# A change to a kernel

A Trainium2 kernel in raw Bass. Each change is traced through the code before it is run; then its result is given, and at the end why.

## The inputs

From the reference program:

~~~python
D_MODEL = 1024
BATCH = 1
SEQ = 512
DEPTH = 2
GRID_W = 64
CTX_LEN = 256
N_MIXERS = 2
RET_HEADS = 4
RET_QK_DIM = D_MODEL // RET_HEADS
RET_V_DIM = 2 * D_MODEL // RET_HEADS
RET_CHUNK = 128
ROPE_BASE = 10000.0
NA_HEADS = 16
NA_HEAD_DIM = D_MODEL // NA_HEADS
NA_MAX_KH = 8
NA_KW = 16
FFN_DIM = 2816
CONV_W = 3
NORM_EPS = 1e-6
kernel_name = "hybrid_retention_natten_convffn_dit"
_drawn_inputs = setup_inputs
def setup_inputs(seed: int = 0) -> dict:
    key = jax.random.key(seed)
    ks = jax.random.split(key, 24)
    f32 = jnp.float32
    n_ret = (DEPTH + 1) // 2
    n_na = DEPTH // 2
    kh = min(NA_MAX_KH, SEQ // GRID_W)
    nrm = lambda k, shape, fan_in: jax.random.normal(k, shape, f32) * fan_in ** -0.5
    hk = RET_HEADS * RET_QK_DIM
    hv = RET_HEADS * RET_V_DIM
    dlog0 = jnp.asarray(np.log(-np.log(1.0 - 2.0 ** (-5.0 - np.arange(RET_HEADS)))).astype(np.float32))
    return {
        "x": jax.random.normal(ks[0], (BATCH, SEQ, D_MODEL), f32),
        "c": jax.random.normal(ks[1], (BATCH, D_MODEL), f32),
        "ctx": jax.random.normal(ks[2], (BATCH, CTX_LEN, D_MODEL), f32),
        "c_ctx": jax.random.normal(ks[3], (D_MODEL,), f32),
        "ada_w": nrm(ks[4], (DEPTH, D_MODEL, 6 * D_MODEL), D_MODEL),
        "ada_b": 0.02 * jax.random.normal(ks[5], (DEPTH, 6 * D_MODEL), f32),
        "norm1_w": 1.0 + 0.02 * jax.random.normal(ks[6], (DEPTH, D_MODEL), f32),
        "norm2_w": 1.0 + 0.02 * jax.random.normal(ks[7], (DEPTH, D_MODEL), f32),
        "ret_w_in": nrm(ks[8], (n_ret, D_MODEL, 2 * hk + 2 * hv), D_MODEL),
        "ret_decay_fwd": dlog0[None] + 0.01 * jax.random.normal(ks[9], (n_ret, RET_HEADS), f32),
        "ret_decay_bwd": dlog0[None] + 0.01 * jax.random.normal(ks[10], (n_ret, RET_HEADS), f32),
        "ret_w_out": nrm(ks[11], (n_ret, hv, D_MODEL), hv),
        "na_w_qkv": nrm(ks[12], (n_na, D_MODEL, 3 * D_MODEL), D_MODEL),
        "na_rpb": 0.02 * jax.random.normal(ks[13], (n_na, NA_HEADS, 2 * kh - 1, 2 * NA_KW - 1), f32),
        "na_w_out": nrm(ks[14], (n_na, D_MODEL, D_MODEL), D_MODEL),
        "ffn_w_up": nrm(ks[15], (DEPTH, D_MODEL, 2 * FFN_DIM), D_MODEL),
        "ffn_conv_w": nrm(ks[16], (DEPTH, CONV_W, 2 * FFN_DIM), CONV_W),
        "ffn_conv_b": 0.02 * jax.random.normal(ks[17], (DEPTH, 2 * FFN_DIM), f32),
        "ffn_w_down": nrm(ks[18], (DEPTH, FFN_DIM, D_MODEL), FFN_DIM),
        "final_norm_w": 1.0 + 0.02 * jax.random.normal(ks[19], (D_MODEL,), f32),
    }
def setup_inputs(seed=0):
    import zlib
    import numpy as np
    out = dict(_drawn_inputs(seed))
    spreads = {}
    factors = {'norm1_w': 2.852,
     'norm2_w': 3.109,
     'na_rpb': 49.229,
     'ffn_conv_b': 3.662,
     'final_norm_w': 7.915}
    for name, (base, spread) in spreads.items():
        noise = np.random.default_rng([zlib.crc32(name.encode()), seed]).standard_normal(out[name].shape)
        drawn = base * np.exp(spread * noise) if base else spread * noise
        out[name] = __import__('jax').numpy.asarray(drawn.astype(out[name].dtype))
    for name, factor in factors.items():
        out[name] = (out[name] * factor).astype(out[name].dtype)
    return out
~~~

## The kernel

This version passes the check below. Parts that the changes do not touch are left out, as marked.

~~~python
from contextlib import ExitStack, contextmanager
import numpy as np
import concourse.bass as bass
from concourse import mybir
F32 = mybir.dt.float32
F32R = mybir.dt.float32r
ALU = mybir.AluOpType
ACT = mybir.ActivationFunctionType
P = 128
D = 1024
KC = D // P
LAT, CTX = 512, 256
TOK = LAT + CTX
# ... lines 14 to 16 left out
VC = RV // P
# ... lines 18 to 34 left out
SMALL = (("cond", 16), ("norm_w", 40), ("ada_b", 96), ("dlog", 8), ("cos_r", 8), ("sin_r", 8),
         ("cos_c", 64), ("sin_c", 64), ("conv", 2 * FC * 8), ("ident", P))
# ... lines 37 to 56 left out
    for (t, base, n), (_, k) in zip(was, steps):
# ... lines 58 to 66 left out
        before = self.taken[i].now()
# ... lines 68 to 78 left out
def backbone(nc, x_in, weights, ada_first, ada, cond_rows, small_in, bias_in, masks_in, park, out):
    ctx = ExitStack()
    with ctx:
        def sem(name):
            return ctx.enter_context(nc.semaphore(name))
        def sb(name, shape, dt=F32, stack=ctx):
            return stack.enter_context(nc.sbuf_tensor(name, shape, dt))
# ... lines 86 to 89 left out
        h_hi = sb("h_hi", [P, KC, TOK], F32R)
        h_lo = sb("h_lo", [P, KC, TOK], F32R)
        raw = [sb(f"raw{i}", [P, D]) for i in range(2)]
        w_hi = [sb(f"w_hi{i}", [P, D], F32R) for i in range(2)]
# ... lines 94 to 101 left out
        S = [sb(f"scratch{i}", [P, 1024 if i == 3 else 896]) for i in range(4)]
# ... lines 103 to 113 left out
        ident = cols["ident"]
# ... lines 115 to 152 left out
        o_ps = ctx.enter_context(nc.psum_tensor("o_ps", [P, VC, LAT], F32))
        sums = o_ps[:, 3, 0:2 * TT]
        spread = o_ps[:, 0:2, :].rearrange("p a t -> p (a t)")
        shifts = [o_ps[:, n % 2, 2 * n:2 * n + 2] for n in range(len(PE_SHIFTS))]
# ... lines 157 to 171 left out
        norm_t, h_hi_done, h_lo_done = sem("norm_t"), sem("h_hi_done"), sem("h_lo_done")
# ... lines 173 to 191 left out
        def value_groups(first):
            a0 = [(4 + j, acc[0][:, j * LAT:(j + 1) * LAT]) for j in range(2)]
            if not first:
                return a0, [], [(t, o_ps[:, t, :]) for t in range(4)]
            return a0, [(j, acc[1][:, j * LAT:(j + 1) * LAT]) for j in range(2)], [(t, o_ps[:, t, :]) for t in (2, 3)]
# ... lines 197 to 249 left out
            load_rel(0, 1)
            pool.wait_ge(masks_loaded, 16)
            pool.wait_ge(set_up, 2 + len(zeros))
            pool.wait_ge(rel_in, rels.up(32))
            make_bias(0)
            make_bias(1)
            with turns(pool, NP - 1, [(rels, 32), (biases, 6), (taken, 8)]) as c:
                pool.wait_ge(bias_done, biases.now())
                load_rel(c + 1, 0)
                load_rel(c + 1, 1)
                pool.wait_ge(rel_in, rels.up(32))
                for hh in range(2):
                    pool.wait_ge(s_taken, taken.up(4) + 1)
                    make_bias(hh)
            pool.wait_ge(npv_done, 2 * NP)
            pool.wait_ge(parked, 16)
            pool.dma_start(x[:, 0:4, 0:LAT], park[:, 0:4, :]).then_inc(x_back[0], 16)
            pool.dma_start(x[:, 4:KC, 0:LAT], park[:, 4:KC, :]).then_inc(x_back[1], 16)
        @block.tensor
        def _(pe):
            A = AccLine()
            chunk, diags = Tally(), Tally()
            squares_added, h_split, p_split, gates_split, act_split = (Tally() for _ in range(5))
            v_split, qk_split = Tally(), Tally()
            slot = [0]
            out_at, out_w, out_tiles = [0], [None], {}
            def open_acc():
                i, _, before, _ = A.next()
                if before is not None:
                    pe.wait_ge(acc_taken[i], before)
                return acc[i]
            def open_at(i):
                _, _, before, _ = A.next_at(i)
                if before is not None:
                    pe.wait_ge(acc_taken[i], before)
                return acc[i]
            def next_chunk():
                pe.wait_ge(lo_split, chunk.up())
                i = slot[0]
                slot[0] = 1 - i
                return w_hi[i], w_lo[i]
            def product(tile, w, blocks, hi, lo, parts, ready=None):
                last = len(blocks) - 1
                for n, b in enumerate(blocks):
                    if ready is not None:
                        ready(n)
                    for m, (wt, mv) in enumerate(((w[0], hi), (w[0], lo), (w[1], hi))):
                        for c0, cn, _ in parts:
                            mm = nc.tensor.matmul(tile[:, c0:c0 + cn], wt[:, b * P:(b + 1) * P], mv[:, n, c0:c0 + cn],
                                                  start=(n == 0 and m == 0), stop=(n == last and m == 2))
                mm.then_inc(acc_full, 1)
            def project(hi, lo, parts, ready=None):
                w = next_chunk()
                product(open_acc(), w, range(KC), hi, lo, parts, ready)
            def start():
                pe.wait_ge(set_up, 1)
                token_sums(KC, TOK)
                spread_roots(PARTS)
                pe.wait_ge(cond_done, 1)
                shift_row(1)
                shift_row(2)
            def shift_row(k):
                n = PE_SHIFTS.index(k)
                pe.wait_ge(ada_start_in[k], 16)
                if n == 0:
                    pe.wait_ge(spread_copied, 1)
                elif n > 1:
                    pe.wait_ge(shift_taken, n - 1)
                for j in range(KC):
                    mm = nc.tensor.matmul(shifts[n], ada_start[k][:, 1, j * P:(j + 1) * P], silu_c[:, j, :],
                                          start=(j == 0), stop=(j == KC - 1))
                mm.then_inc(shift_made, 1)
            def token_sums(n, width):
                pe.wait_ge(sq_added, squares_added.up(n))
                for t in range(width // P):
                    mm = nc.tensor.matmul(sums[:, 2 * t:2 * t + 2], ss[:, t * P:(t + 1) * P], ones[:, 0:2], start=True, stop=True)
                mm.then_inc(sums_done, 1)
            def spread_roots(parts):
                pe.wait_ge(roots_ready, diags.up())
                for t in range((parts[-1][0] + parts[-1][1]) // P):
# ... lines 330 to 341 stand in the diff
                                          start=False, stop=(t == width // P - 1))
                mm.then_inc(sums_done, 1)
            def project_two(parts, ready, tiles=None):
                jobs = []
                for j in range(2):
                    w = next_chunk()
                    jobs.append((open_acc() if tiles is None else open_at(tiles[j]), w))
                for n in range(KC):
                    ready(n)
                    for tile, w in jobs:
                        for m, (wt, mv) in enumerate(((w[0], h_hi), (w[0], h_lo), (w[1], h_hi))):
                            for c0, cn, _ in parts:
                                mm = nc.tensor.matmul(tile[:, c0:c0 + cn], wt[:, n * P:(n + 1) * P], mv[:, n, c0:c0 + cn],
                                                      start=(n == 0 and m == 0), stop=(n == KC - 1 and m == 2))
                        if n == KC - 1:
                            mm.then_inc(acc_full, 1)
            def h_ready(first):
                return lambda n: pe.wait_ge(h_lo_done, first + n + 1)
            def head_front(first):
                if first:
                    ready = h_ready(h_split.now())
                    h_split.up(KC)
                    token_values(True, ready)
                for _ in range(4):
                    project(h_hi, h_lo, PARTS)
                if not first:
                    out_projection()
                    token_values(False, None)
            def token_values(first, ready):
                groups = value_groups(first)
                open_at(0)
                if first:
                    open_at(1)
                for s in range(4):
                    wh, wl = next_chunk()
                    for d in range(2):
                        k, last = 2 * s + d, s == 3 and d == 1
                        if ready is not None:
                            ready(k)
                        for group, full in zip(groups, (acc_full, acc_full, v_full)):
                            for t, tile in group:
                                for m, (hs, ws) in enumerate(((h_hi, wh), (h_lo, wh), (h_hi, wl))):
                                    mm = nc.tensor.matmul(tile, hs[:, k, t * P:(t + 1) * P], ws[:, d * RV:(d + 1) * RV],
                                                          start=(k == 0 and m == 0), stop=(last and m == 2))
                            if last and group:
                                mm.then_inc(full, 1)
                        if first and k == 4:
                            shift_row(PE_SHIFTS[4])
                    if s < 3:
                        mm.then_inc(v_used, 1)
                    if first and s < 2:
                        shift_row(PE_SHIFTS[2 + s])
            def scores(i):
                _, _, before, _ = A.next_at(1)
                if i == 0:
                    pe.wait_ge(acc_taken[1], before)
                    pe.wait_ge(qk_lo_done, qk_split.up(4))
                elif i > 1:
                    pe.wait_ge(acc_taken[1], before - 1)
                for k0, q0, qn, c0, _, _, _ in BLOCKS[i]:
                    tile = score_place(i, c0, qn)
                    for d in range(2):
                        for m, (kt, q_left) in enumerate(((qk_hi, qk_hi), (qk_hi, qk_lo), (qk_lo, qk_hi))):
                            mm = nc.tensor.matmul(tile, kt[:, d, k0:k0 + P], q_left[:, 2 + d, q0:q0 + qn],
                                                  start=(d == 0 and m == 0), stop=(d == 1 and m == 2))
                mm.then_inc(acc_full, 1)
            def values(i):
                context = i == 6
                pe.wait_ge(p_lo_done, p_split.up())
                for vc in range(VC):
                    tile = acc[0][:, vc * CTX:(vc + 1) * CTX] if context else o_ps[:, vc, :]
                    for n, (_, _, qn, p0, _, _, t) in enumerate(BLOCKS[i]):
                        c0 = t * RV + vc * P
                        for m, (vt, pt) in enumerate(((vg_hi, p_hi), (vg_hi, p_lo), (vg_lo, p_hi))):
                            mm = nc.tensor.matmul(tile, vt[:, c0:c0 + P], pt[i % 2][:, p0:p0 + qn],
                                                  start=((context or i == 0) and n == 0 and m == 0),
                                                  stop=(i >= 5 and n == len(BLOCKS[i]) - 1 and m == 2))
                mm.then_inc(acc_full if context else pv_done, 1)
            def project_at(i, ready=None):
                w = next_chunk()
                product(open_at(i), w, range(KC), h_hi, h_lo, PARTS, ready)
# ... lines 423 to 465 left out
            def ffn(parts):
                ready = h_ready(h_split.now())
                first = True
                for size in GROUPS:
# ... lines 470 to 475 left out
                    with turns(pe, size - first, A.steps(2) + [(chunk, 2)]):
                        project(h_hi, h_lo, parts)
                        project(h_hi, h_lo, parts)
# ... lines 479 to 507 left out
            def block_scores(i):
                hh, a = divmod(i, QB)
                pe.wait_ge(s_taken, s_left.now() + max(i, 1))
                tile = o_ps[:, 1 + i % 2, :]
# ... lines 512 to 517 left out
            def turn_probs(i):
# ... lines 519 to 521 left out
                for t in range(TILES[a][1] + 2):
                    mm = nc.tensor.transpose(tile[:, t * P:(t + 1) * P], prob[a][:, t * P:(t + 1) * P], ident)
                mm.then_inc(acc_full, 1)
            def pair_values(hh):
# ... lines 526 to 528 left out
                for n, t in enumerate((4, 5, 0, 1, 2, 3)):
                    a0, a1 = (0, QB) if t >= 4 else (max(0, t - 1), min(QB, t + 2))
                    for m, (vt, pt) in enumerate(((nv_hi, pt_hi), (nv_hi, pt_lo), (nv_lo, pt_hi))):
                        mm = nc.tensor.matmul(o_ps[:, 0, a0 * P:a1 * P], vt[:, t, hh, :], pt[:, t, a0 * P:a1 * P],
# ... lines 533 to 547 left out
            def values_or_keys():
                w = next_chunk()
                return open_at(1), w, PARTS, acc_full, h_hi, h_lo
            def queries():
                if q_left.began():
                    pe.wait_ge(q_taken, q_left.now())
                q_left.up()
                return o_ps[:, 3, :], next_chunk(), LATENT, q_full, h_hi, h_lo
            def out_tile(m):
                if m == 2:
                    A.next_at(1)
                    return o_ps[:, 3, :]
                if m in (1, 4):
                    A.next_at(m // 4 ^ 1)
                    return acc[m // 4 ^ 1][:, LAT:]
                return open_at(1 if m in (0, 5, 7) else 0)[:, 0:LAT]
            def outputs(count):
                for b in range(out_at[0], out_at[0] + count):
                    m, n = OUT_ORDER[b]
                    if b % KC == 0:
                        out_w[0] = next_chunk()
                    if n == 0:
                        out_tiles[m] = out_tile(m)
                    w, c = out_w[0], b % KC * P
                    for p, (wt, mv) in enumerate(((w[0], no_hi), (w[0], no_lo), (w[1], no_hi))):
                        mm = nc.tensor.matmul(out_tiles[m], wt[:, c:c + P], mv[:, n, :], start=(n == 0 and p == 0),
                                              stop=(n == NP - 1 and p == 2))
                    if n == NP - 1:
                        mm.then_inc(acc_full, 1)
                    elif b % KC == KC - 1:
                        mm.then_inc(out_used, 1)
                out_at[0] += count
            def turn_pair_values():
                tile = open_at(0)
                for t in range(TT):
                    mm = nc.tensor.transpose(tile[:, t * P:(t + 1) * P], S[2][:, t * P:(t + 1) * P], ident)
                mm.then_inc(acc_full, 1)
            def pair(following):
                pe.wait_ge(acc_taken[1], A.taken[1].now())
                pe.wait_ge(q_taken, q_left.now())
                block_scores(0)
                block_scores(1)
                if following:
                    v = values_or_keys()
                    part(v, 0, 4)
                else:
                    outputs(4)
                for i in range(8):
                    if i + 2 < 8:
                        block_scores(i + 2)
                    if i == 4:
                        pair_values(0)
                    turn_probs(i)
                    if following:
                        if i < 2:
                            part(v, 4 + 2 * i, 6 + 2 * i)
                        elif i == 2:
                            k = values_or_keys()
                            part(k, 0, 2)
                        elif i < 6:
                            part(k, 2 * (i - 2), 2 * (i - 1))
                        elif i == 6:
                            q = queries()
                            part(q, 0, 3)
                        else:
                            part(q, 3, 8)
                    else:
                        if i == 1:
                            pe.wait_ge(no_taken, NP)
                        outputs(3 if i == 6 else 2)
                pair_values(1)
                s_left.up(8)
                pairs_done.up()
                if following:
                    turn_pair_values()
                else:
                    outputs(NP - 1)
                    pe.wait_ge(no_taken, NP + 1)
                    outputs(4 + 4 * NP)
            start()
            head_front(True)
            head_attention(True)
            steps = [(chunk, 16), (diags, 1), (squares_added, VC), (p_split, 7), (v_split, 4), (qk_split, 4), (gates_split, VC)]
            with turns(pe, RH - 1, A.steps_at(*HEAD_A) + steps):
                head_front(False)
# ... lines 633 to 642 stand in the diff
            turn_pair_values()
            pair(True)
            steps = [(chunk, 6), (s_left, 16), (probs_ready, 16), (pairs_done, 2), (q_left, 2)]
            with turns(pe, (NP - 2) // 2, A.steps_at(18, 4) + steps):
                for _ in range(2):
                    pair(True)
# ... lines 649 to 657 stand in the diff
            A = AccLine()
            raws, slot = [Tally(), Tally()], [0]
            roots = Tally()
            squares_added, normed, dists, ropes, p_split, value_steps, o_left = (Tally() for _ in range(7))
            gated_chunks, gates_split, convs, products, decays = Tally(), Tally(), Tally(), Tally(), Tally()
            v_chunks, v_ends = Tally(), Tally()
            def split():
                i = slot[0]
                slot[0] = 1 - i
                act.wait_ge(raw_in[i], raws[i].up(16))
                nc.scalar.activation(w_hi[i][:, :], raw[i][:, :], ACT.Copy).then_inc(hi_split, 1)
            def wait_full():
                i, full, _, after = A.next()
                act.wait_ge(acc_full, full)
                return i, acc[i]
            def wait_after():
                i, full, _, after = A.next()
                act.wait_ge(acc_full, full)
                return i, after
            def squares(src, n, width, loaded=None):
                for k in range(n):
                    if loaded is not None and k % 2 == 0:
                        act.wait_ge(loaded[k // 2], 16)
                    if k >= 2:
                        act.wait_ge(sq_added, squares_added.now() + k - 1)
                    nc.scalar.activation(S[k % 2][:, 0:width], src[:, k, 0:width], ACT.Square).then_inc(sq_done, 1)
                squares_added.up(n)
            def root(n, width):
                nc.scalar.activation(nothing[:, :], ones[:, 0:1], ACT.Sqrt)
                act.wait_ge(sums_done, roots.up())
                t = width // P
                nc.scalar.activation(rms[:, 0:t], sums[:, 0:2 * t].rearrange("p (t c) -> p t c", c=2)[:, :, 0],
                                     ACT.Sqrt, bias=EPS, scale=1.0 / n).then_inc(root_done, 1)
            def x_final():
                act.wait_ge(acc_taken[0], A.taken[0].now())
                act.wait_ge(acc_taken[1], A.taken[1].now())
            def final_square(i, after, m0, j, width, place=None):
                act.wait_ge(acc_taken[i], after)
                act.wait_ge(sq_added, squares_added.up() - 2)
                xm = x[:, bass.ds(m0 + j, 1), 0:width].rearrange("p a t -> p (a t)")
                nc.scalar.activation(S[j % 2 if place is None else place][:, 0:width], xm, ACT.Square)\
                  .then_inc(sq_done, 1)
            def start_norm():
                act.wait_ge(spread_done, 1)
                nc.scalar.activation(ss[:, :], spread[:, 0:TOK], ACT.Copy).then_inc(spread_copied, 1)
                nc.scalar.activation(logs[:, :, 0:2], cols["dlog"].rearrange("p (h c) -> p h c", c=2), ACT.Exp)\
                  .then_inc(logs_done, 1)
                split()
                for k in range(KC):
                    act.wait_ge(norm_t, normed.up())
                    if k >= 2:
                        act.wait_ge(h_lo_done, k - 1)
                    for c0, cn, c in PARTS:
                        ins = nc.scalar.activation(S[k % 2][:, c0:c0 + cn], S[2 + k % 2][:, c0:c0 + cn], ACT.Identity,
                                                   scale=norm_a[:, k, c:c + 1], bias=mod[:, 0, k, c:c + 1])
                    ins.then_inc(h_made, 1)
                    act.wait_ge(h_made, k + 1)
                    nc.scalar.activation(h_hi[:, k, :], S[k % 2][:, 0:TOK], ACT.Copy).then_inc(h_hi_done, 1)
                    if k == 1:
                        split()
                    elif k in (3, 5, 7):
                        value_split()
            def norm(layer, shift, parts):
                width = TOK if len(parts) > 1 else LAT
                root(D, width)
                for k in range(KC):
                    act.wait_ge(norm_t, normed.up())
                    for c0, cn, c in parts:
                        ins = nc.scalar.activation(h_hi[:, k, c0:c0 + cn], S[2 + k % 2][:, c0:c0 + cn], ACT.Identity,
                                                   bias=mod[:, layer, shift + k, c:c + 1])
                    ins.then_inc(h_hi_done, 1)
            def key_hi(j):
                i, tile = wait_full()
                nc.scalar.activation(qk_hi[:, j, LAT:TOK], tile[:, LAT:TOK], ACT.Copy).then_inc(qk_hi_done, 1)
                split()
                act.wait_ge(rope_done, ropes.up())
                nc.scalar.activation(qk_hi[:, j, 0:LAT], S[2][:, 0:LAT], ACT.Copy).then_inc(qk_hi_done, 1)
            def wait_at(i):
                _, full, _, _ = A.next_at(i)
                act.wait_ge(acc_full, full)
# ... lines 738 to 778 left out
            def head_attention(first):
# ... lines 780 to 796 left out
                nc.scalar.activation(vo[:, :, 0:LAT], o_ps[:, :, :], ACT.Copy).then_inc(o_taken, 1)
# ... lines 798 to 915 left out
            def take_queries():
                act.wait_ge(q_full, q_tiles.up())
                for hh in range(2):
                    nc.scalar.activation(nq[0:ND, hh, :], o_ps[hh * ND:(hh + 1) * ND, 3, :], ACT.Copy, scale=ND ** -0.5)\
# ... lines 920 to 927 left out
            def pair(c, following):
# ... lines 929 to 946 left out
                nc.scalar.activation(no_hi[:, bass.ds(c, 1), :].rearrange("p a t -> p (a t)"), o_ps[:, 0, :], ACT.Copy)\
# ... lines 948 to 978 left out
        def _(dve):
# ... lines 980 to 988 left out
            def split():
# ... lines 990 to 992 left out
                nc.vector.tensor_tensor(w_lo[i][:, :], raw[i][:, :], w_hi[i][:, :].bitcast(F32), ALU.subtract)\
# ... lines 994 to 1020 left out
            def start_norm():
# ... lines 1022 to 1047 left out
                def low(k):
                    dve.wait_ge(h_hi_done, h_hi_made.up())
                    nc.vector.tensor_tensor(h_lo[:, k, :], S[k % 2][:, 0:TOK], h_hi[:, k, :].bitcast(F32), ALU.subtract)\
# ... lines 1051 to 1092 left out
            def norm(layer, which, shift, parts, by_column):
# ... lines 1094 to 1111 left out
                for k in range(KC):
                    dve.wait_ge(norm_t, normed.up())
                    dve.wait_ge(h_hi_done, h_hi_made.up())
                    for c0, cn, c in parts:
                        ins = nc.vector.scalar_tensor_tensor(h_lo[:, k, c0:c0 + cn], S[2 + k % 2][:, c0:c0 + cn],
                                                             mod[:, layer, shift + k, c:c + 1],
                                                             h_hi[:, k, c0:c0 + cn].bitcast(F32), ALU.add, ALU.subtract)
# ... lines 1119 to 1381 left out
            def maximum(i):
# ... lines 1383 to 1386 left out
                nc.vector.tensor_tensor_reduce(S[i % 2][:, 0:n], o_ps[:, 1 + i % 2, 0:n], bias[hh][:, MASKS[a], 0:n], 1.0, -3e38,
# ... lines 1388 to 1417 left out
            def take_queries():
                dve.wait_ge(q_full, q_tiles.up())
                for hh in range(2):
                    dve.wait_ge(n_hi_done, n_hi_made.up())
                    ins = nc.vector.scalar_tensor_tensor(nq[ND:P, hh, :], o_ps[hh * ND:(hh + 1) * ND, 3, :], ND ** -0.5,
# ... lines 1423 to 1433 left out
            def pair(c, following):
# ... lines 1435 to 1459 left out
                nc.vector.tensor_tensor(lo, o_ps[:, 0, :], hi.bitcast(F32), ALU.subtract).then_inc(no_taken, 1)
# ... lines 1461 to 1480 left out
            def out_tile(m):
                if m == 2:
                    return 1, o_ps[:, 3, :]
# ... lines 1484 to 1592 left out
def kernel(**inputs):
# ... lines 1594 to 1607 left out
    parts = {
# ... lines 1609 to 1613 left out
        "conv": taps, "ident": np.eye(P, dtype=np.float32),
# ... lines 1615 to 1627 left out
~~~

## The check

Each version is built for the chip and then run in the instruction-level simulator with its race detector on. The run must end, and the outputs must be finite and agree with the reference within bounds. A version can fail by a data race, a semaphore race, a deadlock, NaN or inf, wrong values, a read of memory that it has not written, or a refusal by the build. The simulator fills memory that was never written with NaN and refuses most reads of bytes that still belong to an earlier tile.

## Change 1, to the kernel above

~~~diff
--- before.py
+++ after.py
@@ -330,12 +330,16 @@
                     mm = nc.tensor.matmul(spread[:, t * P:(t + 1) * P], rms[:, t:t + 1].to_broadcast([P, P]), ident,
                                           start=True, stop=True)
                 mm.then_inc(spread_done, 1)
+            def keep_busy(n):
+                for _ in range(n):
+                    nc.tensor.matmul(o_ps[:, 2, :], w_hi[0][:, 0:P], h_hi[:, 0, 0:LAT], start=True, stop=True)
             def final_sums(width):
                 pe.wait_ge(sq_added, squares_added.up(KC) - 1)
                 for t in range(width // P):
                     mm = nc.tensor.matmul(sums[:, 2 * t:2 * t + 2], ss[:, t * P:(t + 1) * P], ones[:, 0:2],
                                           start=(t == 0), stop=False)
                 mm.then_inc(sq_added, 1)
+                keep_busy(4)
                 pe.wait_ge(sq_done, squares_added.now())
                 for t in range(width // P):
                     mm = nc.tensor.matmul(sums[:, 2 * t:2 * t + 2], S[1][:, t * P:(t + 1) * P], ones[:, 0:2],
@@ -633,10 +637,14 @@
                 head_attention(False)
             out_projection(True)
             final_sums(TOK)
+            keep_busy(3)
             spread_roots(PARTS)
+            keep_busy(12)
             ffn(PARTS)
             final_sums(TOK)
+            keep_busy(3)
             spread_roots(PARTS)
+            keep_busy(12)
             project_two(PARTS, h_ready(h_split.now()), (1, 0))
             part(queries(), 0, KC)
             pe.wait_ge(set_up, 10)
@@ -649,9 +657,12 @@
             pair(False)
             h_split.up(KC)
             final_sums(LAT)
+            keep_busy(3)
             spread_roots(LATENT)
+            keep_busy(8)
             ffn(LATENT)
             final_sums(LAT)
+            keep_busy(3)
             spread_roots(LATENT)
         @block.scalar
         def _(act):
~~~

### Trace

1. The diff, hunk by hunk.
   - Hunk 1 adds `keep_busy(n)`: n matmuls into `o_ps[:, 2, :]`, stationary `w_hi[0][:, 0:P]`, moving `h_hi[:, 0, 0:LAT]`, with no wait and no increment. It also puts `keep_busy(4)` inside `final_sums`, between the `sq_added` increment and the `sq_done` wait.
   - Hunk 2 adds `keep_busy(3)` before and `keep_busy(12)` after `spread_roots(PARTS)`, before `ffn(PARTS)` and again before `project_two`.
   - Hunk 3 adds 3 and 8 around `spread_roots(LATENT)` before `ffn(LATENT)`, and 3 before the last `spread_roots`.

2. Legality. `w_hi` and `h_hi` are F32R SBUF tensors, already used as stationary and moving operands in `product`. The output is 512 fp32 columns, which is 2048 bytes, one full bank. `start=True` overwrites, so a stale partial cannot be added. Every operand is legal.

3. Does the scratch bank clobber live PSUM? `sums` lies in `o_ps[:, 3, ...]` and `spread` in `o_ps[:, 0:2, :]`. Bank 2 is distinct from both, so the open group in `sums` (`stop=False`, then `start=False`) keeps its written bits: the Trainium skill limits what a first matmul clears to its own 2 KiB bank. This suspicion closes.

4. Who else uses bank 2? Before the first site, ACT reads `o_ps[:, :, :]` into `vo` with `o_taken`; `out_projection` consumes that later, but its lines are left out. At the attention pairs, `maximum` reads `o_ps[:, 1 + i % 2]`. The final sites come after `pair(False)`, whose matmuls consume probabilities formed from those scores. No fault is established from the bank.

5. Are the SBUF reads ordered against their writers? First `h_hi`. ACT's `norm` does, for k = 0: `act.wait_ge(norm_t, normed.up())`, then writes `h_hi[:, 0, c0:c0+cn]` over `PARTS`, with `then_inc(h_hi_done, 1)`. It holds no wait on a PE read at this point. `norm_t` comes from DVE; its use of `spread` needs the roots that `spread_roots` makes, whose last matmul does `mm.then_inc(spread_done, 1)`.

6. The order on PE at the second site is: spread matmuls, `spread_done` increment, `keep_busy(12)`, `project_two`. The increment rides on a matmul issued before the twelve. PE completes matmuls in program order, so `spread_done` says nothing of the twelve that follow.

7. Could a later PE increment cover them? In `project_two`, `next_chunk()` only waits on `lo_split`; `open_at` only waits on `acc_taken`; then `ready(0)` waits `h_lo_done >= first + 1`. The first increment there is `mm.then_inc(acc_full, 1)` at n == 7. The low part for k = 0 needs `h_hi_done`, hence ACT's write of `h_hi[:, 0]` already made. So no PE signal after the twelve can precede that write. The unseen `norm` lines in DVE cannot wait on one either, without deadlocking the passing code.

8. Do the accesses also meet in time? After `spread_done`, DVE forms one 768-column chunk, then ACT writes. Twelve 512-column matmuls take at least about 12 × 216 ns = 2.6 µs by the skill's warm gap. DVE's chunk at one element per cycle is about 0.8 µs plus fixed cost, so the write to chunk 0 falls in or near the run of reads. Semaphores do not order it in any case.

9. The remaining sites. The 12 before `ffn(PARTS)` and the 8 before `ffn(LATENT)` read the same `h_hi[:, 0, 0:LAT]` that the following `norm` rewrites; `project_two` there also waits `ready(n)` before its first matmul, though lines 470 to 475 of `ffn` are left out. The 3 and 4 come ahead of a PE increment (`spread_done`) on the way to `norm`, so for `h_hi` they are ordered.

10. What of `w_hi[0]`? ACT's `split()` waits only `raw_in[i]` itself before writing `w_hi[i]`; protection comes from earlier waits in the caller. A prefetch for the next chunk can fill slot 0 while a dummy matmul reads it. The callers' lines are left out, so this remains a second suspicion.

11. Weighing. Values would stay right, since bank 2's dummy results are overwritten by later starts, and nothing blocks. The fault met first is the unordered PE read of `h_hi[:, 0, 0:LAT]` against ACT's write in `norm`, present on every schedule. The forecast is a data race.

Verdict before the run: it fails with a data race (chance of passing: 6 in 100).

### Result

The version failed with a data race.

~~~text
RaceCondition: Single-core race (core 0)
WRITE(h_hi) without proper synchronization with prior op READ(h_hi) which is PE instruction #3593, but this WRITE is only synchronized with PE instructions through #3581.
Prior Instruction I-2295 :  PE Matmult out=[dt.float32@o_ps_set+1024:[[2048, 128], [1, 512]]] in=[dt.float32r@h_hi_set:[[6144, 128], [1, 512]], dt.float32r@w_hi0_set:[[1024, 128], [1, 128]]] start_tensor_calc=True stop_tensor_calc=True tile_size=(128, 128) tile_position=(0, 0) 
Current Instruction I-5976 : ACT Activation wait:S[norm_t]>=9 out=[dt.float32r@h_hi_set:[[6144, 128], [1, 512]]] in=[dt.float32@scratch2_set:[[896, 128], [1, 512]], dt.float32@mod_set+48:[[192, 128], [1, 1]], 1, 0] func=ActivationFunctionType.Identity 
~~~

## Trying a fix

Steps 5, 6 and 9 found it. The message's PE read #3593 is the last of `keep_busy(12)`; #3581, twelve earlier, fits the last spread matmul. `norm_t>=9`, after `start_norm`'s eight, names the first `norm`. Constant operands also close step 10's `w_hi[0]` suspicion.

~~~diff
--- before.py
+++ after.py
@@ -332,6 +332,6 @@
                 mm.then_inc(spread_done, 1)
             def keep_busy(n):
-                for _ in range(n):
-                    nc.tensor.matmul(o_ps[:, 2, :], w_hi[0][:, 0:P], h_hi[:, 0, 0:LAT], start=True, stop=True)
+                for _ in range(4 * n):
+                    nc.tensor.matmul(o_ps[:, 2, 0:P], ident, ident, start=True, stop=True)
             def final_sums(width):
                 pe.wait_ge(sq_added, squares_added.up(KC) - 1)
~~~

Every call now reads only `ident`, which PE already reads in `spread_roots` from `start()` on and which no printed line rewrites, so no later ACT write meets these reads. Four 128-column matmuls replace each 512-column one. No wait or count changes. The remaining risk is bank 2: the first site's writes passed before the message, but left-out lines of `ffn` may use that bank at later sites. A pass is likely. Chance of passing: 83 in 100.

The patched version passed the check.

The run confirms that dummy matmuls on `ident` race with nothing the simulator sees, at all the sites together; the patched version was not run on a chip. It cures the fault by removing the conflicting read, adds no order and keeps all the filler sites. It gives up the F32R operands and writes a quarter of bank 2's columns. It was tested only as a whole, so no single site is proven alone.

## Why change 1 failed

The deciding rule is the checker's, in the message: a write must be synchronized with every earlier read of the same bytes by another engine. An increment covers the matmul that carries it and those before it, not those issued after it.

Before the change, `spread_done` was enough. PE's reads of `h_hi` came ahead of the spread matmuls, and no printed matmul stood between them and the wait for the new chunks (lines of `ffn` are left out).

On a chip the late read could alter only the dummy product in bank 2, which no printed line uses as a result, so by the code only the checker objects (not run).

The trace in hindsight. Steps 5 to 7 decided it: `spread_done` precedes the twelve matmuls, and PE raises no further signal before ACT's write. The duration in step 8 is not needed.

Step 5's "the roots that `spread_roots` makes" is false: `root` makes square roots in `rms`, and `spread_roots` only broadcasts `rms` into `spread`.

Steps 6 and 7 work the case before `project_two`; the message names the earlier one before `ffn(PARTS)`, which step 9 lists as having the same fault. Step 9's `ffn` part has lines left out; the message confirms it for the 12 before `ffn(PARTS)`, while the 8 before `ffn(LATENT)` were not reached.

Step 10's `w_hi[0]` doubt rests on left-out callers, and the runs do not settle it; the patched version no longer reads `w_hi` there. Step 11's reason that bank 2's dummy results are overwritten by later starts does not hold for the last `keep_busy(3)`: only `spread_roots(LATENT)` follows it, and that writes bank 0. No printed line uses those results. Step 4's bank 2 doubt was reasonable with lines left out. The patched version still writes columns 0 to 127 of that bank at each site and passed, so the check found no conflict in those columns.

To carry over. When filler matmuls are added after the last semaphore increment of a phase, check whether any buffer they read is rewritten by another engine with no wait that covers them; a constant operand avoids the question for the reads, but not for the bank they write.
